# A change to a kernel

A Trainium2 kernel in raw Bass for eight cores. Each change is traced through the code before it is run; then its result is given, and at the end why.

## The inputs

From the reference program:

~~~python
D_MODEL = 1024
BATCH = 8
SEQ = 2048
DEPTH = 4
GRID_W = 64
CTX_LEN = 256
N_MIXERS = 3
Q_BLOCK = 128
ROPE_THETA = 10000.0
LN_EPS = 1e-5
RMS_EPS = 1e-6
NEG_INF = -1e30
A_HEADS = 8
A_KV_HEADS = 2
A_HEAD_DIM = 128
B_HEADS = 16
B_KV_HEADS = 4
B_HEAD_DIM = 64
WINDOW = 128
C_HEADS = 8
C_HEAD_DIM = 64
N_GROUPS = 4
EXPERTS_PER_GROUP = 8
EXPERT_FF = 512
TOP_K = 2
N_A = (DEPTH + 2) // 3
N_B = (DEPTH + 1) // 3
N_C = DEPTH // 3
DEEPNORM_ALPHA = (2.0 * DEPTH) ** 0.25
DEEPNORM_BETA = (8.0 * DEPTH) ** -0.25
kernel_name = 'hybrid_diffusion_backbone'
def setup_inputs(seed: int = 0) -> dict:
    key = jax.random.key(seed)
    ks = iter(jax.random.split(key, 32))
    D = D_MODEL
    def nrm(shape, scale):
        return jax.random.normal(next(ks), shape, jnp.float32) * scale
    a_qkv = (A_HEADS + 2 * A_KV_HEADS) * A_HEAD_DIM
    b_qkv = (B_HEADS + 2 * B_KV_HEADS) * B_HEAD_DIM
    c_qkv = 3 * 2 * C_HEADS * C_HEAD_DIM
    n_exp = N_GROUPS * EXPERTS_PER_GROUP
    return {
        'x': nrm((BATCH, SEQ, D), 1.0),
        'c': nrm((BATCH, D), 1.0),
        'ctx': nrm((BATCH, CTX_LEN, D), 1.0),
        'c_ctx': nrm((D,), 1.0),
        'w_mod': nrm((DEPTH, D, 6 * D), 0.5 * D ** -0.5),
        'b_mod': nrm((DEPTH, 6 * D), 0.02),
        'ln_gain': 1.0 + nrm((DEPTH, 2, D), 0.02),
        'ln_bias': nrm((DEPTH, 2, D), 0.02),
        'a_w_qkv': nrm((N_A, D, a_qkv), D ** -0.5),
        'a_q_gain': 1.0 + nrm((N_A, A_HEAD_DIM), 0.02),
        'a_k_gain': 1.0 + nrm((N_A, A_HEAD_DIM), 0.02),
        'a_w_o': nrm((N_A, A_HEADS * A_HEAD_DIM, D), DEEPNORM_BETA * (A_HEADS * A_HEAD_DIM) ** -0.5),
        'b_w_qkv': nrm((N_B, D, b_qkv), D ** -0.5),
        'b_sink': nrm((N_B, B_HEADS), 0.5),
        'b_w_o': nrm((N_B, B_HEADS * B_HEAD_DIM, D), DEEPNORM_BETA * (B_HEADS * B_HEAD_DIM) ** -0.5),
        'c_w_qkv': nrm((N_C, D, c_qkv), D ** -0.5),
        'c_lam_q1': nrm((N_C, C_HEAD_DIM), 0.1),
        'c_lam_k1': nrm((N_C, C_HEAD_DIM), 0.1),
        'c_lam_q2': nrm((N_C, C_HEAD_DIM), 0.1),
        'c_lam_k2': nrm((N_C, C_HEAD_DIM), 0.1),
        'c_subln_gain': 1.0 + nrm((N_C, 2 * C_HEAD_DIM), 0.02),
        'c_w_o': nrm((N_C, 2 * C_HEADS * C_HEAD_DIM, D), DEEPNORM_BETA * (2 * C_HEADS * C_HEAD_DIM) ** -0.5),
        'moe_w_group': nrm((DEPTH, D, N_GROUPS), D ** -0.5),
        'moe_b_group': nrm((DEPTH, N_GROUPS), 0.01),
        'moe_w_expert': nrm((DEPTH, D, n_exp), D ** -0.5),
        'moe_b_expert': nrm((DEPTH, n_exp), 0.01),
        'moe_w_gate': nrm((DEPTH, N_GROUPS, EXPERTS_PER_GROUP, D, EXPERT_FF), D ** -0.5),
        'moe_w_up': nrm((DEPTH, N_GROUPS, EXPERTS_PER_GROUP, D, EXPERT_FF), D ** -0.5),
        'moe_w_down': nrm((DEPTH, N_GROUPS, EXPERTS_PER_GROUP, EXPERT_FF, D), DEEPNORM_BETA * EXPERT_FF ** -0.5),
    }
~~~

## The kernel

This version passes the check below. Parts that the changes do not touch are left out, as marked.

~~~python
import contextlib
import itertools
import math
import numpy as np
import concourse.bass as bass
import concourse.mybir as mybir
from concourse.bass_utils import run_bass_kernel_spmd
F32 = mybir.dt.float32
BF16 = mybir.dt.bfloat16
I32 = mybir.dt.int32
AF = mybir.ActivationFunctionType
ALU = mybir.AluOpType
AX = mybir.AxisListType
D = 1024
SEQ = 2048
NCTX = 256
NT = SEQ + NCTX
NTILE = NT // 128
DEPTH = 4
ALPHA = (2.0 * DEPTH) ** 0.25
LN_EPS = 1e-5
RMS_EPS = 1e-6
THETA = 10000.0
ST = [(0, 512), (512, 512), (1024, 512), (1536, 512), (2048, 256)]
DMA_RING = 8
RING_OF = {"conv": 6}
def ring_len(name):
    return RING_OF.get(name, DMA_RING)
MAXB = 67
WSLOT = 12288
NSLOT = 6
CONV_US = 8.5
class _Op:
    __slots__ = ("eng", "fn", "deps", "dma", "sig", "dsem", "dval", "idx", "bg", "ring", "reg")
    def __init__(self, eng, fn, deps, dma, idx, ring):
        self.ring = ring
        self.reg = None
        self.eng = eng
        self.fn = fn
        self.deps = deps
        self.dma = dma
        self.sig = 0
        self.dsem = None
        self.dval = 0
        self.idx = idx
        self.bg = False
class Prog:
    ENGS = ("pe", "act", "dve", "pool", "sp")
    def __init__(self, nc):
        self.nc = nc
        self.ops = []
        self.last_w = {}
        self.readers = {}
        self.dma_hist = {}
        self.last_on = {}
        self.bar = {}
        self.cur = None
    def add(self, eng, fn, r=(), w=(), dma=False, bg=False, ring=None):
        deps = set()
        for b in r:
# ... lines 61 to 72 left out
        ring = ring or eng
        op = _Op(eng, fn, deps, dma, idx, ring)
        op.bg = bg
# ... lines 76 to 90 left out
        return idx
    def barrier(self):
        s = set(self.last_on.values())
        for h in self.dma_hist.values():
            s |= {d for d in h[-DMA_RING:] if not self.ops[d].bg}
        for e in self.ENGS:
            self.bar[e] = set(s) | self.bar.get(e, set())
    def pe(self, fn, r=(), w=()):
        return self.add("pe", fn, r, w)
    def act(self, fn, r=(), w=()):
        return self.add("act", fn, r, w)
    def dve(self, fn, r=(), w=()):
        return self.add("dve", fn, r, w)
    def pool(self, fn, r=(), w=()):
        return self.add("pool", fn, r, w)
    def dma(self, eng, fn, r=(), w=(), bg=False, ring=None):
        return self.add(eng, fn, r, w, dma=True, bg=bg, ring=ring)
    def emit(self):
# ... lines 109 to 121 left out
        cnt = {e: 0 for e in self.ENGS}
# ... lines 123 to 139 left out
        with contextlib.ExitStack() as es:
            csem = {e: es.enter_context(nc.semaphore("s_" + e)) for e in self.ENGS}
            dsem = {}
            for e in dcount:
                for k in range(min(ring_len(e), dcount[e])):
                    dsem[(e, k)] = es.enter_context(nc.semaphore("d_%s_%d" % (e, k)))
            block = es.enter_context(nc.Block())
            by_eng = {e: [op for op in ops if op.eng == e] for e in self.ENGS}
            def run(engname, eng):
                waited = {}
                held = {}
                def waits(deps, known):
                    for d in sorted(deps):
                        dop = ops[d]
                        if dop.dma:
                            sem, val, key = dsem[dop.dsem], dop.dval, ("d",) + dop.dsem
                        else:
                            sem, val, key = csem[dop.eng], dop.sig, ("c", dop.eng)
                        if known.get(key, 0) >= val:
                            continue
                        known[key] = val
                        eng.wait_ge(sem, val)
                def one(op, known):
                    waits([d for d in op.deps if ops[d].dma or op.dma or not (ops[d].eng == "pe" and engname == "pe")], known)
                    ins = op.fn(eng)
                    if op.dma:
                        ins.then_inc(dsem[op.dsem], 16)
                    elif op.sig:
                        ins.then_inc(csem[engname], 1)
# ... lines 169 to 199 left out
                if engname == "sp":
                    for e in self.ENGS:
                        if cnt[e] > 0 and e != "sp":
                            eng.wait_ge(csem[e], cnt[e])
                    for e in dcount:
                        if e.startswith("gx"):
# ... lines 206 to 212 left out
            def _(eng):
                run("pe", eng)
            @block.scalar
            def _(eng):
                run("act", eng)
            @block.vector
            def _(eng):
                run("dve", eng)
            @block.gpsimd
            def _(eng):
                run("pool", eng)
            @block.sync
            def _(eng):
                run("sp", eng)
def _consts():
    ident = np.eye(128, dtype=np.float32)
    def rmat(hd):
        nf = hd // 4
        R = np.zeros((128, 128), np.float32)
        for b in range(0, 128, hd):
            for ax in range(2):
                o = b + ax * 2 * nf
                for f in range(nf):
                    R[o + f, o + nf + f] = -1.0
                    R[o + nf + f, o + f] = 1.0
        return np.ascontiguousarray(R.T)
# ... lines 239 to 241 left out
        row = (t // 64).astype(np.float32)
# ... lines 243 to 272 left out
INPUT_SHAPES = {
# ... lines 274 to 284 left out
def build_nc(n_layers=DEPTH):
    nc = bass.Bass("TRN2", target_bir_lowering=False)
    I = {k: nc.dram_tensor(k, v, F32, kind="ExternalInput").ap() for k, v in INPUT_SHAPES.items()}
    out = nc.dram_tensor("out", [SEQ, D], F32, kind="ExternalOutput").ap()
    xs = nc.dram_tensor("xs_scr", [NT, D], F32, kind="Internal").ap()
    md = nc.dram_tensor("md_scr", [4, 2, 6 * D], F32, kind="Internal").ap()
    hd_ = nc.dram_tensor("h_scr", [NT, D], BF16, kind="Internal").ap()
    ys = nc.dram_tensor("y_scr", [MAXB * 128, D], F32, kind="Internal").ap()
    wc = [nc.dram_tensor("wc_scr%d" % k, [32, 128, WSLOT], BF16, kind="Internal").ap() for k in range(n_layers)]
    base = [16512]
    def alloc(name, shape, dt, off=None):
        nbytes = int(np.prod(shape[1:])) * (2 if dt == BF16 else 4)
        if off is None:
            off = base[0]
            base[0] += (nbytes + 63) // 64 * 64
        return nc.alloc_sbuf_tensor_at(name, shape, dt, offset=off)
# ... lines 301 to 306 left out
    sT = alloc("sT", [128, 8, 2], F32)
    modT = alloc("modT", [128, 8, 8], F32)
    small = alloc("small", [128, 64], F32)
    esb = alloc("esb", [128, 16], F32)
    lnp = alloc("lnp", [128, 2, D], F32)
    gb = alloc("gb", [128, 2, D], F32)
# ... lines 313 to 317 left out
    wts = alloc("wts", [128, 2, NTILE], F32)
    lst = alloc("lst", [128, MAXB], I32)
    btab = alloc("btab", [1, 68, 4], I32)
    rscr = alloc("rscr", [128, 64], F32)
    onesF = alloc("onesF", [1, 128], F32)
    W0 = base[0]
    KB = 1024
# ... lines 325 to 335 left out
    WBASE = W0
# ... lines 337 to 339 left out
    hrow = alloc("hrow", [128, 2, D], F32, W0 + 84 * KB)
# ... lines 341 to 359 left out
    assert NSLOT * WSLOT * 2 <= 144 * KB
    ohr = alloc("ohr", [128, 2 * NTILE, 128], BF16, W0 + 120 * KB)
    ohq = alloc("ohq", [128, 2 * NTILE, MAXB], BF16, W0 + 120 * KB + 9216)
    ohx = alloc("ohx", [128, 2 * NTILE, 2, MAXB], BF16, W0 + 120 * KB + 9216 + 4864)
    S = [alloc("S%d" % i, [128, 512], F32, M0 + 18 * KB + 2 * KB * i) for i in range(4)]
    hTf = alloc("hTf", [128, 8, 128], F32, M0 + 18 * KB + 2 * KB * 3)
    Ball = alloc("Ball", [128, 6, 512], BF16, M0 + 26 * KB)
    Bs = [Ball[:, i, :] for i in range(6)]
    xt = [alloc("xt%d" % i, [128, D], F32, o) for i, o in enumerate((M0 + 32 * KB, M0 + 36 * KB, W0 + 48 * KB, W0 + 52 * KB))]
    end = M0 + 40 * KB
    assert end <= 229344, end
    wm = [alloc("wm%d" % i, [128, 8, 512], F32, W0 + 16 * KB * i) for i in range(2)]
    m_sb = alloc("m_sb", [2, 6 * D], F32, W0 + 32 * KB)
    bm = alloc("bm", [2, 6 * D], F32, W0 + 56 * KB)
    psall = nc.alloc_psum_tensor("psall", [128, 4096], F32)
    ps = [psall[:, i * 512:(i + 1) * 512] for i in range(8)]
    PS = ["ps%d" % i for i in range(8)]
    P = Prog(nc)
    P.dma("sp", lambda e: e.dma_start(out=identF[:], in_=I["k_ident"]), w=["identF"])
    P.dma("pool", lambda e: e.dma_start(out=rt128[:], in_=I["k_rt128"]), w=["rt128"])
    P.dma("pool", lambda e: e.dma_start(out=rt64[:], in_=I["k_rt64"]), w=["rt64"])
    P.dve(lambda e: e.memset(ones_bf[:], 1.0), w=["ones_bf"])
    P.dve(lambda e: e.memset(onesF[:], 1.0), w=["onesF"])
    P.dma("sp", lambda e: e.dma_start(out=aux[:], in_=I["k_aux"]), w=["aux"])
    P.dma("pool", lambda e: e.dma_start(out=ltri[:], in_=I["k_aux"][:, 128:256]), w=["ltri"])
    P.dma("pool", lambda e: e.dma_start(out=identB[:], in_=I["k_ident"]), w=["identB"])
    P.dma("sp", lambda e: e.dma_start(out=cT[:, :, 0], in_=I["c"].rearrange("(c p) -> p c", p=128)), w=["cT"])
    P.dma("sp", lambda e: e.dma_start(out=cT[:, :, 1], in_=I["c_ctx"].rearrange("(c p) -> p c", p=128)), w=["cT"])
    P.act(lambda e: e.activation(out=sT[:], in_=cT[:], func=AF.Silu), r=["cT"], w=["sT"])
    cnt = 0
    for i in range(n_layers):
        for r_ in range(2):
            P.dma("sp", lambda e, i=i, r_=r_: e.dma_start(out=bm[r_:r_ + 1, :], in_=I["b_mod"][i:i + 1, :]), w=["bm"])
        for j in range(12):
            s = cnt % 2
            cnt += 1
            P.dma("sp", lambda e, i=i, j=j, s=s: e.dma_start(
                out=wm[s][:], in_=I["w_mod"][i][:, j * 512:(j + 1) * 512].rearrange("(c p) n -> p c n", p=128)),
                w=["wm%d" % s])
            pb = ps[j % 2]
            for kc in range(8):
                P.pe(lambda e, s=s, kc=kc, pb=pb: e.matmul(pb[0:2, :], lhsT=sT[:, kc, :], rhs=wm[s][:, kc, :],
                                                           start=(kc == 0), stop=(kc == 7)),
                     r=["sT", "wm%d" % s], w=[PS[j % 2]])
            P.dve(lambda e, j=j, pb=pb: e.tensor_tensor(out=m_sb[0:2, j * 512:(j + 1) * 512], in0=pb[0:2, :],
                                                        in1=bm[0:2, j * 512:(j + 1) * 512], op=ALU.add),
                  r=[PS[j % 2], "bm"], w=["m_sb"])
        P.dma("sp", lambda e, i=i: e.dma_start(out=md[i], in_=m_sb[0:2, :]), r=["m_sb"], w=["md%d" % i])
    P.barrier()
    prol = [True]
    def bcast_row(dst_ap, src_row, name, r=()):
        P.dma("sp", lambda e: e.dma_start(out=dst_ap, in_=src_row.rearrange("(o n) -> o n", o=1).broadcast_to([128, src_row.shape[0]])), r=r, w=[name])
    def load_mod(i):
        for slot, (v, row) in enumerate([(0, 0), (1, 0), (0, 1), (1, 1)]):
            P.dma("sp", lambda e, slot=slot, v=v, row=row: e.dma_start(
                out=modT[:, slot, :], in_=md[i][row, v * D:(v + 1) * D].rearrange("(c p) -> p c", p=128)),
                r=["md%d" % i], w=["modT%d" % slot])
        for slot in (1, 3):
            P.dve(lambda e, slot=slot: e.tensor_scalar(out=modT[:, slot, :], in0=modT[:, slot, :], scalar1=1.0,
                                                       scalar2=None, op0=ALU.add), r=["modT%d" % slot], w=["modT%d" % slot])
    def load_gate(i, v):
        for row in range(2):
            bcast_row(gb[:, row, :], md[i][row, v * D:(v + 1) * D], "gb%d" % row, r=["md%d" % i])
    def load_ln(i, j):
        bcast_row(lnp[:, 0, :], I["ln_gain"][i, j, :], "lnp0")
        bcast_row(lnp[:, 1, :], I["ln_bias"][i, j, :], "lnp1")
    def ln_stats(t, src, nm_src):
        o, z = 32 * (t % 2), "_%d" % (t % 2)
        st6 = rscr[:, o:o + 12].rearrange("p (a b) -> p a b", a=2)
        for h in range(2):
            P.dve(lambda e, h=h: e.bn_stats(out=st6[:, h, :], in_=src[:, h * 512:(h + 1) * 512]), r=[nm_src], w=["st6" + z])
        P.dve(lambda e: e.bn_aggr(out=rscr[:, o + 12:o + 14], in_=rscr[:, o:o + 12]), r=["st6" + z], w=["mv" + z])
        P.act(lambda e: e.activation(out=rscr[:, o + 14:o + 15], in_=rscr[:, o + 13:o + 14], func=AF.Ln, bias=small[:, 0:1], scale=1.0),
              r=["mv" + z, "small"], w=["sd" + z])
        P.act(lambda e: e.activation(out=rscr[:, o + 15:o + 16], in_=rscr[:, o + 14:o + 15], func=AF.Exp, scale=-0.5), r=["sd" + z], w=["rstd" + z])
    def ln_apply(t, src, dst, nm_src, nm_dst):
        o, z = 32 * (t % 2), "_%d" % (t % 2)
        P.dve(lambda e: e.tensor_scalar(out=rscr[:, o + 16:o + 17], in0=rscr[:, o + 12:o + 13], scalar1=rscr[:, o + 15:o + 16], scalar2=-1.0,
                                        op0=ALU.mult, op1=ALU.mult), r=["mv" + z, "rstd" + z], w=["nb" + z])
        P.act(lambda e: e.activation(out=dst, in_=src, func=AF.Identity, scale=rscr[:, o + 15:o + 16], bias=rscr[:, o + 16:o + 17]),
              r=[nm_src, "rstd" + z, "nb" + z], w=[nm_dst])
        P.pool(lambda e: e.tensor_tensor(out=dst, in0=dst, in1=lnp[:, 0, :], op=ALU.mult), r=[nm_dst, "lnp0"], w=[nm_dst])
        P.pool(lambda e: e.tensor_tensor(out=dst, in0=dst, in1=lnp[:, 1, :], op=ALU.add), r=[nm_dst, "lnp1"], w=[nm_dst])
    def build_hT_tile(src, nm_src, t, sc_slot, sh_slot, pb2):
        for c in range(8):
            pb = ps[pb2 + c // 4]
            P.pe(lambda e, c=c, pb=pb: e.transpose(out=pb[:, (c % 4) * 128:(c % 4 + 1) * 128],
                                                   in_=src[:, c * 128:(c + 1) * 128], identity=identF[:]),
                 r=[nm_src, "identF"], w=[PS[pb2 + c // 4]])
        for c in range(8):
            pb = ps[pb2 + c // 4]
            pin = pb[:, (c % 4) * 128:(c % 4 + 1) * 128]
            dst = hT[:, c, t * 128:(t + 1) * 128]
            if c < 4:
                P.act(lambda e, pin=pin, dst=dst, c=c: e.activation(out=dst, in_=pin, func=AF.Identity,
                                                                    scale=modT[:, sc_slot, c:c + 1],
                                                                    bias=modT[:, sh_slot, c:c + 1]),
                      r=[PS[pb2 + c // 4], "modT%d" % sc_slot, "modT%d" % sh_slot], w=["hT_%d_0" % t])
            else:
                P.dve(lambda e, pin=pin, dst=dst, c=c: e.tensor_scalar(out=dst, in0=pin, scalar1=modT[:, sc_slot, c:c + 1],
                                                                       scalar2=modT[:, sh_slot, c:c + 1], op0=ALU.mult,
                                                                       op1=ALU.add),
                      r=[PS[pb2 + c // 4], "modT%d" % sc_slot, "modT%d" % sh_slot], w=["hT_%d_1" % t])
    def hT_names(t0, n):
        return ["hT_%d_%d" % (t, z) for t in range(t0 // 128, (t0 + n) // 128) for z in range(2)]
    def wsrc_of(i):
        return [I["moe_w_gate"][i].rearrange("g e (p c) n -> (g e) p (c n)", c=8),
                I["moe_w_up"][i].rearrange("g e (p c) n -> (g e) p (c n)", c=8),
                I["moe_w_down"][i].rearrange("g e (p c) n -> (g e) p (c n)", c=4)]
    KCOLS = {0: 1536, 1: 1536, 2: 3072}
    wq_s = [None] + [nc.dram_tensor("wq_scr%d" % k, [128, 8 * KCOLS[k % 3]], BF16, kind="Internal").ap() for k in range(1, n_layers)]
    wo_s = [None] + [nc.dram_tensor("wo_scr%d" % k, [128, 8 * D], BF16, kind="Internal").ap() for k in range(1, n_layers)]
    cvq = []
    for i_ in range(n_layers):
        if i_:
            wi = [I["a_w_qkv"], I["b_w_qkv"], I["c_w_qkv"]][i_ % 3][i_ // 3].rearrange("(c p) n -> p c n", p=128)
            wo_i = [I["a_w_o"], I["b_w_o"], I["c_w_o"]][i_ % 3][i_ // 3].rearrange("(c p) n -> p c n", p=128)
            nk = KCOLS[i_ % 3]
            for c in range(0, 8, 2):
                cvq.append((i_ - 1, wq_s[i_][:, c * nk:(c + 2) * nk].rearrange("p (c n) -> p c n", c=2), wi[:, c:c + 2, :], "wqs%d" % i_))
            for c in range(0, 8, 4):
                cvq.append((i_ - 1, wo_s[i_][:, c * D:(c + 4) * D].rearrange("p (c n) -> p c n", c=4), wo_i[:, c:c + 4, :], "wos%d" % i_))
        for ex in range(32):
            for q in range(3):
                cvq.append((i_, wc[i_][ex][:, q * 4096:(q + 1) * 4096], wsrc_of(i_)[q][ex], "wc_%d_%d" % (i_, ex)))
    cvt = [0.0]
    def conv_one():
        _, dst, src, nm = cvq.pop(0)
        P.dma("pool", lambda e: e.dma_start(out=dst, in_=src, **({"max_dma_last_dim": 4096} if nm[1] == "c" else {})), w=[nm + "_%d" % len(cvq)], bg=True, ring="conv")
        cvn.setdefault(nm, []).append(nm + "_%d" % len(cvq))
    cvn = {}
    def conv_time(i, us):
        cvt[0] += us
        while cvt[0] >= CONV_US:
            cvt[0] -= CONV_US
            conv_some(i, 1)
    def conv_some(i, k):
        for _ in range(k):
            if cvq and cvq[0][0] <= i + 1:
                conv_one()
    def conv_flush(i):
        while cvq and cvq[0][0] <= i:
            conv_one()
    nblk = [0]
    def gather_tile(t):
        k = t % 4
        for q in range(2):
            P.dma("pool", lambda e, q=q: e.indirect_dma_start(
                out=yg[:, k, q, :], out_offset=None, in_=ys,
                in_offset=bass.IndirectOffsetOnAxis(ap=dest[:, q, t:t + 1], axis=0)),
                r=["dest"] + ["ys_%d" % b for b in range(nblk[0])], w=["yg%d_%d" % (k, q)])
    def load_x1(t):
        P.dma("sp", lambda e: e.dma_start(out=cx[t % 5][:], in_=xs[t * 128:(t + 1) * 128, :]), r=["xs_%d" % t], w=["cx%d" % (t % 5)])
    def combine_tile(t):
        k = t % 4
        row = 0 if t < 16 else 1
        if t == 0:
            for u in range(3):
                gather_tile(u)
                load_x1(u)
        if t + 3 < comb_tiles[0]:
            gather_tile(t + 3)
            load_x1(t + 3)
        y0, y1 = yg[:, k, 0, :], yg[:, k, 1, :]
        n0, n1, xn = "yg%d_0" % k, "yg%d_1" % k, "cx%d" % (t % 5)
        P.dve(lambda e: e.tensor_scalar(out=y0, in0=y0, scalar1=wts[:, 0, t:t + 1], scalar2=None, op0=ALU.mult),
              r=[n0, "wts"], w=[n0])
        P.dve(lambda e: e.scalar_tensor_tensor(out=y0, in0=y1, scalar=wts[:, 1, t:t + 1], in1=y0, op0=ALU.mult, op1=ALU.add),
              r=[n0, n1, "wts"], w=[n0])
        P.dve(lambda e: e.tensor_tensor(out=y0, in0=y0, in1=gb[:, row, :], op=ALU.mult), r=[n0, "gb%d" % row], w=[n0])
        P.dve(lambda e: e.scalar_tensor_tensor(out=cx[t % 5][:], in0=cx[t % 5][:], scalar=ALPHA, in1=y0, op0=ALU.mult, op1=ALU.add),
              r=[n0, xn], w=[xn])
    comb_tiles = [0]
    P.dve(lambda e: e.memset(small[:, 0:1], LN_EPS), w=["small"])
    P.dve(lambda e: e.memset(small[:, 1:2], RMS_EPS), w=["small"])
    def layer(i):
# ... lines 536 to 546 left out
        scale = hd ** -0.5
# ... lines 548 to 554 left out
        def x_load(t):
            if i == 0:
                src_d = I["x"][t * 128:(t + 1) * 128, :] if t < 16 else I["ctx"][(t - 16) * 128:(t - 15) * 128, :]
            else:
                src_d = xs[t * 128:(t + 1) * 128, :]
            P.dma("sp", lambda e: e.dma_start(out=xt[t % 4][:], in_=src_d), r=["xs_%d" % t], w=["xt%d" % (t % 4)])
        def p1a_a(t):
            if i == 0:
                for u in ([0, 1, 2] if t == 0 else [t + 2]):
                    if u < NTILE:
                        x_load(u)
            else:
                combine_tile(t)
                ln_stats(t, cx[t % 5][:], "cx%d" % (t % 5))
        def p1a_n(t):
            s = t % 4
            if i > 0:
                ln_apply(t, cx[t % 5][:], xt[s][:], "cx%d" % (t % 5), "xt%d" % s)
                P.dma("sp", lambda e, s=s, t=t: e.dma_start(out=xs[t * 128:(t + 1) * 128, :], in_=xt[s][:]),
                      r=["xt%d" % s], w=["xs_%d" % t])
        def p1a_b(t):
            s = t % 4
            lat = t < 16
            build_hT_tile(xt[s][:], "xt%d" % s, t, 1 if lat else 3, 0 if lat else 2, 2 * (t % 2))
        lag = 1 if i == 0 else 2
        for t in range(NTILE + lag):
            if t < NTILE:
                p1a_a(t)
            if 1 <= t < NTILE + 1:
                p1a_n(t - 1)
            if t >= lag:
                p1a_b(t - lag)
        P.barrier()
        P.dma("sp", lambda e: e.dma_start(out=cosT[:], in_=tabd[0]), w=["cosT"])
        load_gate(i, 2)
        load_ln(i, 0)
        P.dma("sp", lambda e: e.dma_start(out=wr[:, :, 0:4], in_=I["moe_w_group"][i].rearrange("(c p) n -> p c n", p=128)), w=["wr0"])
        P.dma("sp", lambda e: e.dma_start(out=wr[:, :, 4:36], in_=I["moe_w_expert"][i].rearrange("(c p) n -> p c n", p=128)), w=["wr1"])
        bcast_row(brb[:, 0:4], I["moe_b_group"][i, :], "brb0")
        bcast_row(brb[:, 4:36], I["moe_b_expert"][i, :], "brb1")
        if i + 1 < n_layers:
            load_mod(i + 1)
        P.dma("sp", lambda e: e.dma_start(out=sinT[:], in_=tabd[1]), w=["sinT"])
# ... lines 598 to 600 left out
        elif kind == 1:
            bcast_row(esb[:], I["b_sink"][0, :], "esb")
            P.act(lambda e: e.activation(out=esb[:], in_=esb[:], func=AF.Exp), r=["esb"], w=["esb"])
            P.dma("pool", lambda e: e.dma_start(out=maskb[:], in_=I["k_mask"]), w=["maskb"])
        else:
            lam_init = 0.8 - 0.6 * math.exp(-0.3 * i)
# ... lines 607 to 625 left out
        def nS():
            sidx[0] = (sidx[0] + 1) % 4
            return S[sidx[0]], "S%d" % sidx[0]
        def nB():
            bidx[0] = (bidx[0] + 1) % 6
            return Bs[bidx[0]], "B%d" % bidx[0]
        wcnt = [0]
        def load_wchunk(cols_list):
            s = wcnt[0] % 4
            wcnt[0] += 1
            for (d0, s0, n) in cols_list:
                P.dma("sp" if i else "pool", lambda e, s=s, d0=d0, s0=s0, n=n: e.dma_start(
                    out=wring[s][:, :, d0:d0 + n], in_=wqkv[:, :, s0:s0 + n]), r=cvn.get("wqs%d" % i, []),
                    w=["wring%d%s" % (s, "b" if d0 else "")])
            return wring[s], "wring%d" % s
        pcnt = [0]
        def proj_fm(wt, wnm, dstT, dst_c, dst_nm, mode):
            for (t0, n) in ST:
# ... lines 644 to 687 left out
                else:
# ... lines 689 to 701 left out
                    else:
                        P.act(lambda e, pA=pA, n=n, dst=dst: e.activation(out=dst, in_=pA[:, 0:n], func=AF.Identity), r=[nA], w=[dnm])
        def names_fm(nm, c, t0, n):
            res = []
            for (a, b) in ST:
                if a < t0 + n and t0 < a + b:
                    res.append("%s_%d_%d" % (nm, c, a))
            return res
        def plan(g):
            if kind == 0:
                ch = [([(0, (4 * g + j) * 128, 128)], qT, 4 * g + j, "qT", "A_q") for j in range(4)]
                ch.append(([(0, 1024 + g * 128, 128)], kT, 0, "kT", "A_k"))
            elif kind == 1:
                ch = [([(0, (4 * g + j) * 128, 128)], qT, 4 * g + j, "qT", "rope") for j in range(4)]
                ch += [([(0, 1024 + (2 * g + j) * 64, 64), (64, 1024 + (2 * g + j) * 64, 64)], kT, j, "kT", "rope") for j in range(2)]
            else:
                ch = [([(0, (4 * g + j) * 128, 128)], qT, 4 * g + j, "qT", "rope") for j in range(4)]
                ch += [([(0, 1024 + (4 * g + j) * 128, 128)], kT, j, "kT", "rope") for j in range(4)]
            return ch
        vcols, vsrc0, vstep = ((128, 1280, 128), (128, 1280, 128), (512, 2048, 512))[kind]
        def load_wv(g):
            vsrc = vsrc0 + g * vstep
            P.dma("sp" if i else "pool", lambda e: e.dma_start(
                out=wv[:, :, 0:vcols], in_=wqkv[:, :, vsrc:vsrc + vcols]), r=cvn.get("wqs%d" % i, []), w=["wv"])
        ahead = [load_wchunk(c[0]) for c in plan(0)[0:3]]
        for g in range(2):
# ... lines 728 to 757 left out
            def attend(groups, qk_fn, pv_fn, z_on, n, obanks, zbank, out_fn, us):
                conv_time(i, us)
                G = len(groups)
# ... lines 761 to 815 left out
                        def out_fn(h=h, t0=t0, n=n, ob=ob, zb=zb, qn=qn):
                            rz, rzn = nS()
                            P.act(lambda e: e.activation(out=rz[64:128, 0:n], in_=ps[zb][64:128, 0:n], func=AF.Identity), r=[PS[zb] + "_1"], w=[rzn])
                            P.dve(lambda e: e.tensor_tensor(out=rz[0:64, 0:n], in0=ps[zb][0:64, 0:n], in1=rz[64:128, 0:n], op=ALU.add),
                                  r=[PS[zb] + "_0", rzn], w=[rzn])
                            P.act(lambda e: e.activation(out=rz[0:64, 0:n], in_=rz[0:64, 0:n], func=AF.Ln), r=[rzn], w=[rzn])
                            P.act(lambda e: e.activation(out=rz[0:64, 0:n], in_=rz[0:64, 0:n], func=AF.Exp, scale=-1.0), r=[rzn], w=[rzn])
                            for u in range(2):
                                P.dve(lambda e, u=u: e.tensor_tensor(out=qT[64 * u:64 * u + 64, h, t0:t0 + n], in0=ps[ob][64 * u:64 * u + 64, 0:n],
                                                                     in1=rz[0:64, 0:n], op=ALU.mult), r=[PS[ob], rzn], w=[qn])
# ... lines 826 to 845 left out
                        def out_fn(qc=qc, t0=t0, n=n, obs=obs, qn=qn):
                            for m in range(2):
                                h = 2 * qc + m
                                ph = 64 * m
                                zs, zsn = nS()
                                P.act(lambda e, m=m, h=h, zs=zs: e.activation(out=zs[64:128, 0:n], in_=ps[obs[m]][64:128, 0:n], func=AF.Ln,
                                                                              bias=esb[64:128, h:h + 1], scale=1.0), r=[PS[obs[m]], "esb"], w=[zsn])
                                P.act(lambda e, zs=zs: e.activation(out=zs[64:128, 0:n], in_=zs[64:128, 0:n], func=AF.Exp, scale=-1.0), r=[zsn], w=[zsn])
                                P.dve(lambda e, m=m, ph=ph, zs=zs: e.tensor_tensor(out=qT[ph:ph + 64, qc, t0:t0 + n], in0=ps[obs[m]][0:64, 0:n],
                                                                                   in1=zs[64:128, 0:n], op=ALU.mult), r=[PS[obs[m]], zsn], w=[qn])
# ... lines 856 to 918 left out
        def p3_a(t):
# ... lines 920 to 927 left out
            for half in range(2):
                py, pyn = ps[half], PS[half]
                for c in range(8):
                    P.pe(lambda e, c=c, py=py, t=t, half=half: e.matmul(py[:], lhsT=qT[:, c, t * 128:(t + 1) * 128],
                                                                         rhs=w_o[:, c, half * 512:(half + 1) * 512],
                                                                         start=(c == 0), stop=(c == 7)),
                         r=["w_o"] + qn, w=[pyn])
                tb, tbn = S[half], "S%d" % half
                P.dve(lambda e, tb=tb, py=py, half=half, lat=lat: e.tensor_tensor(out=tb[:], in0=py[:], in1=gb[:, 0 if lat else 1, half * 512:(half + 1) * 512],
                                                                                   op=ALU.mult), r=[pyn, "gb%d" % (0 if lat else 1)], w=[tbn])
                P.dve(lambda e, tb=tb, t=t, half=half, s=s: e.scalar_tensor_tensor(out=xr[t % 4][:, half * 512:(half + 1) * 512],
                                                                                    in0=xt[s][:, half * 512:(half + 1) * 512], scalar=ALPHA,
                                                                                    in1=tb[:], op0=ALU.mult, op1=ALU.add),
                      r=[tbn, "xt%d" % s], w=["xr%d" % (t % 4)])
        def p3_ln(t):
            nm = "xr%d" % (t % 4)
            ln_apply(t, xr[t % 4][:], xr[t % 4][:], nm, nm)
            P.dma("sp", lambda e: e.dma_start(out=xs[t * 128:(t + 1) * 128, :], in_=xr[t % 4][:]), r=[nm], w=["xs_%d" % t])
        def load_hrow(row):
            for q, v in ((0, 4), (1, 3)):
                P.dma("sp", lambda e, q=q, v=v: e.dma_start(
                    out=hrow[:, q, :], in_=md[i][row, v * D:(v + 1) * D].rearrange("(o n) -> o n", o=1).broadcast_to([128, D])),
                    r=["md%d" % i], w=["hrow%d" % q])
        def load_static(ex):
            P.dma("sp", lambda e: e.dma_start(out=wbuf[:, ex * WSLOT:(ex + 1) * WSLOT], in_=wc[i][ex]), r=cvn["wc_%d_%d" % (i, ex)], w=["Ws%d" % ex], bg=True, ring="wld")
        load_hrow(0)
        for ex in range(2):
            load_static(ex)
        def p3_b(t):
            k = t % 2
            if t == 16:
                load_hrow(1)
            P.dve(lambda e: e.scalar_tensor_tensor(out=hF[k][:], in0=hrow[:, 0, :], scalar=1.0, in1=xr[t % 4][:], op0=ALU.add, op1=ALU.mult),
                  r=["hrow0", "xr%d" % (t % 4)], w=["hF%d" % k])
            P.dve(lambda e: e.tensor_tensor(out=hF[k][:], in0=hF[k][:], in1=hrow[:, 1, :], op=ALU.add),
                  r=["hrow1", "hF%d" % k], w=["hF%d" % k])
            P.act(lambda e: e.activation(out=hB[k][:], in_=hF[k][:].rearrange("p (k c) -> p c k", c=8), func=AF.Identity),
                  r=["hF%d" % k], w=["hB%d" % k])
            P.dma("sp", lambda e: e.dma_start(out=hd_[t * 128:(t + 1) * 128, :], in_=hB[k][:].rearrange("p c k -> p (c k)")),
                  r=["hB%d" % k], w=["hd_%d" % t])
            pb2 = 2 + 2 * k
            for c in range(8):
                pb = ps[pb2 + c // 4]
# ... lines 971 to 991 left out
        NB = MAXB if need_ctx else 63
# ... lines 993 to 1005 left out
    def route(T, NB):
        A = [x[:, 0:T, :] for x in rA]
        B = [x[:, 0:T] for x in rB]
        R = ["rt"]
        def dv(fn, r=(), w=()):
            P.dve(fn, r=R + list(r), w=R + list(w))
        def tt(out, a, b, op, r=(), w=()):
            dv(lambda e: e.tensor_tensor(out=out, in0=a, in1=b, op=op), r, w)
        def red(out, a, op):
            dv(lambda e: e.tensor_reduce(out=out, in_=a, axis=AX.X, op=op))
        def b3(x, n):
            return x.unsqueeze(2).broadcast_to([128, T, n])
        def row3(x, n):
            return x.unsqueeze(1).broadcast_to([128, T, n])
        G = Lall[:, 0:T, 0:4]
# ... lines 1021 to 1023 left out
        tt(g1, G, b3(gmax, 4), ALU.subtract, w=["ge"])
# ... lines 1025 to 1043 left out
        tt(dl_, m2, m1, ALU.subtract, w=["dl_"])
# ... lines 1045 to 1071 left out
        tt(Pre, Pre, Rk, ALU.add, r=["Rk"])
# ... lines 1073 to 1126 left out
    def moe(NB, li):
        preg = {}
        i_of = [li]
        def free_vals(e, vals):
            vc = e.get_value_cache()
            for x in vals:
                h = vc.lookup(x)
                if h is not None:
                    e.free_register(h.val)
        def drop(e, v, k):
            a = v + k if k else v
            free_vals(e, ([a] if k else []) + [a * 2, a * 2 + WBASE])
        def dmm(e, out_ap, lhsT, v, k, start, stop):
            ins = e.matmul(out_ap, lhsT=lhsT, rhs=wbuf[:, bass.ds(v + k, 512)], start=start, stop=stop)
            drop(e, v, k)
            return ins
        def gath(j):
            k = j % 4
            P.dma("pool", lambda e: e.indirect_dma_start(out=xg[k][:], out_offset=None, in_=hd_,
                                                         in_offset=bass.IndirectOffsetOnAxis(ap=lst[:, j:j + 1], axis=0)),
                  r=["lst"] + ["hd_%d" % t for t in range(comb_tiles[0])], w=["xg%d_%d" % (li, k)], bg=True, ring="gx%d" % li)
        def wload(j):
            def go(e):
                if "r" not in preg:
                    preg["r"] = [e.alloc_register("wl%d_%d" % (z, li)) for z in range(3)]
                e.reg_load(preg["r"], btab[0:1, j, 0:3])
                ve, vf, vs = (e.snap(preg["r"][0], min_val=0, max_val=31), e.snap(preg["r"][1], min_val=0, max_val=1),
                              e.snap(preg["r"][2], min_val=0, max_val=(NSLOT - 1) * WSLOT))
                src = wc[li][bass.ds(ve, 1)].rearrange("o p n -> (o p) n")
                ins = e.dma_start(out=wbuf[:, bass.ds(vs, WSLOT)], in_=src, cond=vf)
                drop(e, vs, 0)
                x = src.offset
                free_vals(e, [x, x * vf, x * vf + vf, x * vf + vf + -1, (x * vf + vf + -1) * 2, ve, vf, vs])
                return ins
            P.dma("sp", go, r=["btab"] + [z for ex in range(32) for z in cvn["wc_%d_%d" % (li, ex)]], w=["Wt%d" % j, "Bk%d" % (j - NSLOT)], bg=True, ring="wld")
        def stA(j):
            k, x = j % 4, j % 2
            for c in range(8):
                P.pe(lambda e, c=c: e.transpose(out=ps[6].bitcast(BF16)[:, c * 128:(c + 1) * 128], in_=xg[k][:, c * 128:(c + 1) * 128], identity=identB[:]),
                     r=["xg%d_%d" % (li, k), "identB"], w=[PS[6]])
            src = ps[6].bitcast(BF16)
            if P.cur is None:
                P.act(lambda e: e.activation(out=xT[x][:].rearrange("p c n -> p (c n)"), in_=src, func=AF.Identity), r=[PS[6]], w=["xT%d" % x])
            else:
                P.dve(lambda e: e.tensor_copy(out=xT[x][:].rearrange("p c n -> p (c n)"), in_=src), r=[PS[6]], w=["xT%d" % x])
        def stB(j):
            x = j % 2
            deps = ["Ws%d" % ex for ex in range(min(j + 1, NSLOT))] + (["Wt%d" % j] if j >= NSLOT else [])
            for q in range(2):
                pb, pn = ps[2 * q + x], PS[2 * q + x]
                for c in range(8):
                    def f(e, q=q, c=c, pb=pb):
                        if q == 0 and c == 0:
                            if "p" not in preg:
                                preg["p"] = [e.alloc_register("ws%d_%d" % (z, li)) for z in range(3)]
                                preg["pv"] = {}
                            r = preg["p"][j % 3]
                            if j % 3 in preg["pv"]:
                                e.free_register(preg["pv"][j % 3].val)
                            e.reg_load(r, btab[0:1, j, 2:3])
                            preg["pv"][j % 3] = e.snap(r, min_val=0, max_val=(NSLOT - 1) * WSLOT)
                        v = preg["pv"][j % 3]
                        return dmm(e, pb[:], xT[x][:, c, :], v, q * 4096 + c * 512, c == 0, c == 7)
# ... lines 1190 to 1194 left out
        def stC(j):
            x = j % 2
            pt = ps[7].bitcast(BF16)
            for c in range(4):
                P.pe(lambda e, c=c: e.transpose(out=pt[:, c * 128:(c + 1) * 128], in_=hid[x][:, c, :], identity=identB[:]),
                     r=["hid%d" % x, "identB"], w=[PS[7]])
            P.dve(lambda e: e.tensor_copy(out=hidT[x][:].rearrange("p c n -> p (c n)"), in_=pt[:, 0:512]), r=[PS[7]], w=["hidT%d" % x])
        def stD(j):
            x = j % 2
            for half in range(2):
                pb, pn = ps[4 + half], PS[4 + half]
                for c in range(4):
                    def f(e, c=c, pb=pb, half=half):
                        v = preg["pv"][j % 3]
                        return dmm(e, pb[:], hidT[x][:, c, :], v, 8192 + c * 1024 + half * 512, c == 0, c == 3)
# ... lines 1210 to 1217 left out
        def at(blk, fn):
            P.cur = (str(li), blk, btab[0:1, 0, 3:4], btw[0]) if blk >= minb else None
            fn(blk)
# ... lines 1221 to 1236 left out
        P.cur = None
# ... lines 1238 to 1250 left out
_CONSTS = None
def kernel(**inputs):
    global _CONSTS
    if _CONSTS is None:
        _CONSTS = _consts()
# ... lines 1256 to 1260 left out
        src = _CONSTS[k] if k.startswith("k_") else inputs[k]
# ... lines 1262 to 1272 left out
~~~

## The check

Each version is built for the chip and then run in the instruction-level simulator with its race detector on. The run must end, and the outputs must be finite and agree with the reference within bounds. A version can fail by a data race, a semaphore race, a deadlock, NaN or inf, wrong values, a read of memory that it has not written, or a refusal by the build. The simulator fills memory that was never written with NaN and refuses most reads of bytes that still belong to an earlier tile. The race detector takes semaphore waits and drains, with what follows from them, as order. Queue order serves between TensorE's matmuls and transposes, except in the row-tile case below; on another engine it does not order a compute instruction's write after an earlier compute instruction's read, whatever the distance. It also counts as data races, when nothing orders them, two engines on one PSUM bank and 32-partition quadrant, reads included; two matmuls from different row tiles of one tiling mode into one bank and quadrant; and two Pool instructions in which different Q7 cores both read or both write the same 16 partitions, the cores being counted from each operand's start partition. A wait on an engine's compute instruction covers its earlier compute instructions. Most reads of SBUF or PSUM bytes last written under another tensor's name are refused, padding included.

## Change 1, to the kernel above

~~~diff
--- before.py
+++ after.py
@@ -368,9 +368,9 @@
     xt = [alloc("xt%d" % i, [128, D], F32, o) for i, o in enumerate((M0 + 32 * KB, M0 + 36 * KB, W0 + 48 * KB, W0 + 52 * KB))]
     end = M0 + 40 * KB
     assert end <= 229344, end
-    wm = [alloc("wm%d" % i, [128, 8, 512], F32, W0 + 16 * KB * i) for i in range(2)]
-    m_sb = alloc("m_sb", [2, 6 * D], F32, W0 + 32 * KB)
-    bm = alloc("bm", [2, 6 * D], F32, W0 + 56 * KB)
+    wm = [alloc("wm%d" % i, [128, 8, 512], F32, W0 + o * KB) for i, o in enumerate((20, 56, 0, 108, 124))]
+    m_sb = [alloc("m_sb%d" % i, [2, 512], F32, W0 + 36 * KB + 2 * KB * i) for i in range(4)]
+    bm = [alloc("bm%d" % i, [2, 512], F32, W0 + (44, 46, 140, 142)[i] * KB) for i in range(4)]
     psall = nc.alloc_psum_tensor("psall", [128, 4096], F32)
     ps = [psall[:, i * 512:(i + 1) * 512] for i in range(8)]
     PS = ["ps%d" % i for i in range(8)]
@@ -386,26 +386,41 @@
     P.dma("sp", lambda e: e.dma_start(out=cT[:, :, 0], in_=I["c"].rearrange("(c p) -> p c", p=128)), w=["cT"])
     P.dma("sp", lambda e: e.dma_start(out=cT[:, :, 1], in_=I["c_ctx"].rearrange("(c p) -> p c", p=128)), w=["cT"])
     P.act(lambda e: e.activation(out=sT[:], in_=cT[:], func=AF.Silu), r=["cT"], w=["sT"])
-    cnt = 0
-    for i in range(n_layers):
-        for r_ in range(2):
-            P.dma("sp", lambda e, i=i, r_=r_: e.dma_start(out=bm[r_:r_ + 1, :], in_=I["b_mod"][i:i + 1, :]), w=["bm"])
-        for j in range(12):
-            s = cnt % 2
-            cnt += 1
-            P.dma("sp", lambda e, i=i, j=j, s=s: e.dma_start(
-                out=wm[s][:], in_=I["w_mod"][i][:, j * 512:(j + 1) * 512].rearrange("(c p) n -> p c n", p=128)),
-                w=["wm%d" % s])
-            pb = ps[j % 2]
+    class ModRun:
+        def __init__(self, chunks, bufs):
+            self.q, self.bufs, self.loaded, self.done = list(chunks), bufs, 0, 0
+            self.fill()
+        def fill(self):
+            while self.loaded < len(self.q) and self.loaded < self.done + len(self.bufs):
+                i, j = self.q[self.loaded]
+                b = self.bufs[self.loaded % len(self.bufs)]
+                z = mcnt[0] % 4
+                mcnt[0] += 1
+                mz[(i, j)] = z
+                P.dma("sp", lambda e: e.dma_start(
+                    out=wm[b][:], in_=I["w_mod"][i][:, j * 512:(j + 1) * 512].rearrange("(c p) n -> p c n", p=128)), w=["wm%d" % b])
+                self.loaded += 1
+        def step(self):
+            if self.done >= len(self.q):
+                return
+            self.fill()
+            i, j = self.q[self.done]
+            b = self.bufs[self.done % len(self.bufs)]
+            z = mz[(i, j)]
+            pb, pn = ps[4 + j % 2], PS[4 + j % 2]
+            P.dma("sp", lambda e: e.dma_start(out=bm[z][:], in_=I["b_mod"][i:i + 1, j * 512:(j + 1) * 512].broadcast_to([2, 512])), w=["bm%d" % z])
             for kc in range(8):
-                P.pe(lambda e, s=s, kc=kc, pb=pb: e.matmul(pb[0:2, :], lhsT=sT[:, kc, :], rhs=wm[s][:, kc, :],
-                                                           start=(kc == 0), stop=(kc == 7)),
-                     r=["sT", "wm%d" % s], w=[PS[j % 2]])
-            P.dve(lambda e, j=j, pb=pb: e.tensor_tensor(out=m_sb[0:2, j * 512:(j + 1) * 512], in0=pb[0:2, :],
-                                                        in1=bm[0:2, j * 512:(j + 1) * 512], op=ALU.add),
-                  r=[PS[j % 2], "bm"], w=["m_sb"])
-        P.dma("sp", lambda e, i=i: e.dma_start(out=md[i], in_=m_sb[0:2, :]), r=["m_sb"], w=["md%d" % i])
-    P.barrier()
+                P.pe(lambda e, kc=kc: e.matmul(pb[0:2, :], lhsT=sT[:, kc, :], rhs=wm[b][:, kc, :], start=(kc == 0), stop=(kc == 7)),
+                     r=["sT", "wm%d" % b], w=[pn])
+            P.dve(lambda e: e.tensor_tensor(out=m_sb[z][:], in0=pb[0:2, :], in1=bm[z][:], op=ALU.add), r=[pn, "bm%d" % z], w=["m_sb%d" % z])
+            P.dma("sp", lambda e: e.dma_start(out=md[i][:, j * 512:(j + 1) * 512], in_=m_sb[z][:]), r=["m_sb%d" % z], w=["md%d_%d" % (i, j)])
+            self.done += 1
+    mcnt, mz = [0], {}
+    def mdn(i, v):
+        return ["md%d_%d" % (i, 2 * v), "md%d_%d" % (i, 2 * v + 1)]
+    mods = ModRun([(k, j) for k in range(min(2, n_layers)) for j in range(12)], [0, 1, 2, 3, 4])
+    for _ in range(4):
+        mods.step()
     prol = [True]
     def bcast_row(dst_ap, src_row, name, r=()):
         P.dma("sp", lambda e: e.dma_start(out=dst_ap, in_=src_row.rearrange("(o n) -> o n", o=1).broadcast_to([128, src_row.shape[0]])), r=r, w=[name])
@@ -413,13 +428,13 @@
         for slot, (v, row) in enumerate([(0, 0), (1, 0), (0, 1), (1, 1)]):
             P.dma("sp", lambda e, slot=slot, v=v, row=row: e.dma_start(
                 out=modT[:, slot, :], in_=md[i][row, v * D:(v + 1) * D].rearrange("(c p) -> p c", p=128)),
-                r=["md%d" % i], w=["modT%d" % slot])
+                r=mdn(i, v), w=["modT%d" % slot])
         for slot in (1, 3):
             P.dve(lambda e, slot=slot: e.tensor_scalar(out=modT[:, slot, :], in0=modT[:, slot, :], scalar1=1.0,
                                                        scalar2=None, op0=ALU.add), r=["modT%d" % slot], w=["modT%d" % slot])
     def load_gate(i, v):
         for row in range(2):
-            bcast_row(gb[:, row, :], md[i][row, v * D:(v + 1) * D], "gb%d" % row, r=["md%d" % i])
+            bcast_row(gb[:, row, :], md[i][row, v * D:(v + 1) * D], "gb%d" % row, r=mdn(i, v))
     def load_ln(i, j):
         bcast_row(lnp[:, 0, :], I["ln_gain"][i, j, :], "lnp0")
         bcast_row(lnp[:, 1, :], I["ln_bias"][i, j, :], "lnp1")
@@ -434,13 +449,11 @@
         P.act(lambda e: e.activation(out=rscr[:, o + 15:o + 16], in_=rscr[:, o + 14:o + 15], func=AF.Exp, scale=-0.5), r=["sd" + z], w=["rstd" + z])
     def ln_apply(t, src, dst, nm_src, nm_dst):
         o, z = 32 * (t % 2), "_%d" % (t % 2)
-        P.dve(lambda e: e.tensor_scalar(out=rscr[:, o + 16:o + 17], in0=rscr[:, o + 12:o + 13], scalar1=rscr[:, o + 15:o + 16], scalar2=-1.0,
-                                        op0=ALU.mult, op1=ALU.mult), r=["mv" + z, "rstd" + z], w=["nb" + z])
-        P.act(lambda e: e.activation(out=dst, in_=src, func=AF.Identity, scale=rscr[:, o + 15:o + 16], bias=rscr[:, o + 16:o + 17]),
-              r=[nm_src, "rstd" + z, "nb" + z], w=[nm_dst])
-        P.pool(lambda e: e.tensor_tensor(out=dst, in0=dst, in1=lnp[:, 0, :], op=ALU.mult), r=[nm_dst, "lnp0"], w=[nm_dst])
-        P.pool(lambda e: e.tensor_tensor(out=dst, in0=dst, in1=lnp[:, 1, :], op=ALU.add), r=[nm_dst, "lnp1"], w=[nm_dst])
-    def build_hT_tile(src, nm_src, t, sc_slot, sh_slot, pb2):
+        P.dve(lambda e: e.scalar_tensor_tensor(out=dst, in0=src, scalar=rscr[:, o + 12:o + 13], in1=lnp[:, 0, :],
+                                               op0=ALU.subtract, op1=ALU.mult), r=[nm_src, "mv" + z, "lnp0"], w=[nm_dst])
+        P.dve(lambda e: e.scalar_tensor_tensor(out=dst, in0=dst, scalar=rscr[:, o + 15:o + 16], in1=lnp[:, 1, :],
+                                               op0=ALU.mult, op1=ALU.add), r=[nm_dst, "rstd" + z, "lnp1"], w=[nm_dst])
+    def build_hT_tile(src, nm_src, t, sc_slot, sh_slot, pb2, n_act):
         for c in range(8):
             pb = ps[pb2 + c // 4]
             P.pe(lambda e, c=c, pb=pb: e.transpose(out=pb[:, (c % 4) * 128:(c % 4 + 1) * 128],
@@ -450,16 +463,16 @@
             pb = ps[pb2 + c // 4]
             pin = pb[:, (c % 4) * 128:(c % 4 + 1) * 128]
             dst = hT[:, c, t * 128:(t + 1) * 128]
-            if c < 4:
+            if c < n_act:
                 P.act(lambda e, pin=pin, dst=dst, c=c: e.activation(out=dst, in_=pin, func=AF.Identity,
                                                                     scale=modT[:, sc_slot, c:c + 1],
                                                                     bias=modT[:, sh_slot, c:c + 1]),
-                      r=[PS[pb2 + c // 4], "modT%d" % sc_slot, "modT%d" % sh_slot], w=["hT_%d_0" % t])
+                      r=[PS[pb2 + c // 4], "modT%d" % sc_slot, "modT%d" % sh_slot], w=["hT_%d_%d" % (t, c // 4)])
             else:
                 P.dve(lambda e, pin=pin, dst=dst, c=c: e.tensor_scalar(out=dst, in0=pin, scalar1=modT[:, sc_slot, c:c + 1],
                                                                        scalar2=modT[:, sh_slot, c:c + 1], op0=ALU.mult,
                                                                        op1=ALU.add),
-                      r=[PS[pb2 + c // 4], "modT%d" % sc_slot, "modT%d" % sh_slot], w=["hT_%d_1" % t])
+                      r=[PS[pb2 + c // 4], "modT%d" % sc_slot, "modT%d" % sh_slot], w=["hT_%d_%d" % (t, c // 4)])
     def hT_names(t0, n):
         return ["hT_%d_%d" % (t, z) for t in range(t0 // 128, (t0 + n) // 128) for z in range(2)]
     def wsrc_of(i):
@@ -485,7 +498,7 @@
     cvt = [0.0]
     def conv_one():
         _, dst, src, nm = cvq.pop(0)
-        P.dma("pool", lambda e: e.dma_start(out=dst, in_=src, **({"max_dma_last_dim": 4096} if nm[1] == "c" else {})), w=[nm + "_%d" % len(cvq)], bg=True, ring="conv")
+        P.dma("pool", lambda e: e.dma_start(out=dst, in_=src), w=[nm + "_%d" % len(cvq)], bg=True, ring="conv")
         cvn.setdefault(nm, []).append(nm + "_%d" % len(cvq))
     cvn = {}
     def conv_time(i, us):
@@ -522,8 +535,7 @@
             load_x1(t + 3)
         y0, y1 = yg[:, k, 0, :], yg[:, k, 1, :]
         n0, n1, xn = "yg%d_0" % k, "yg%d_1" % k, "cx%d" % (t % 5)
-        P.dve(lambda e: e.tensor_scalar(out=y0, in0=y0, scalar1=wts[:, 0, t:t + 1], scalar2=None, op0=ALU.mult),
-              r=[n0, "wts"], w=[n0])
+        P.act(lambda e: e.activation(out=y0, in_=y0, func=AF.Identity, scale=wts[:, 0, t:t + 1]), r=[n0, "wts"], w=[n0])
         P.dve(lambda e: e.scalar_tensor_tensor(out=y0, in0=y1, scalar=wts[:, 1, t:t + 1], in1=y0, op0=ALU.mult, op1=ALU.add),
               r=[n0, n1, "wts"], w=[n0])
         P.dve(lambda e: e.tensor_tensor(out=y0, in0=y0, in1=gb[:, row, :], op=ALU.mult), r=[n0, "gb%d" % row], w=[n0])
@@ -575,15 +587,20 @@
         def p1a_b(t):
             s = t % 4
             lat = t < 16
-            build_hT_tile(xt[s][:], "xt%d" % s, t, 1 if lat else 3, 0 if lat else 2, 2 * (t % 2))
+            build_hT_tile(xt[s][:], "xt%d" % s, t, 1 if lat else 3, 0 if lat else 2, 2 * (t % 2), 4 if i == 0 else 8)
+        run = mods if i == 0 else ModRun([(i + 1, j) for j in range(12 if 1 <= i < n_layers - 1 else 0)], [0, 1])
         lag = 1 if i == 0 else 2
         for t in range(NTILE + lag):
+            if i == 0 or t >= 2:
+                run.step()
             if t < NTILE:
                 p1a_a(t)
             if 1 <= t < NTILE + 1:
                 p1a_n(t - 1)
             if t >= lag:
                 p1a_b(t - lag)
+        while run.done < len(run.q):
+            run.step()
         P.barrier()
         P.dma("sp", lambda e: e.dma_start(out=cosT[:], in_=tabd[0]), w=["cosT"])
         load_gate(i, 2)
@@ -947,7 +964,7 @@
             for q, v in ((0, 4), (1, 3)):
                 P.dma("sp", lambda e, q=q, v=v: e.dma_start(
                     out=hrow[:, q, :], in_=md[i][row, v * D:(v + 1) * D].rearrange("(o n) -> o n", o=1).broadcast_to([128, D])),
-                    r=["md%d" % i], w=["hrow%d" % q])
+                    r=mdn(i, v), w=["hrow%d" % q])
         def load_static(ex):
             P.dma("sp", lambda e: e.dma_start(out=wbuf[:, ex * WSLOT:(ex + 1) * WSLOT], in_=wc[i][ex]), r=cvn["wc_%d_%d" % (i, ex)], w=["Ws%d" % ex], bg=True, ring="wld")
         load_hrow(0)
~~~

### Trace

1. The hunks, in order.
 - Allocations: `wm` becomes five 16 KiB buffers at W0+20, 56, 0, 108 and 124 KiB. `m_sb` becomes four 2 KiB buffers at W0+36 to 44. `bm` becomes four at W0+44, 46, 140 and 142.
 - Prologue: the modulation loop and the `P.barrier()` after it go. `ModRun` (`fill`, `step`), `mcnt`, `mz`, `mdn` and `mods` come in, with four steps run at once on PSUM banks 4 and 5.
 - `load_mod`, `load_gate` and `load_hrow`: the read names become `mdn(i, v)`.
 - `ln_apply`: one DVE, one ACT and two Pool operations become two DVE `scalar_tensor_tensor`.
 - `build_hT_tile`: `n_act` chooses the ACT/DVE split, and the names go by `c // 4`.
 - `conv_one`: `max_dma_last_dim` is dropped.
 - `combine_tile`: the first scaling moves from DVE to ACT.
 - Phase 1a: `run.step()` in the tile loop, a drain loop after it, and a new `ModRun` for each later layer.

2. Addresses of the new buffers, in KiB from W0: wm2 0-16, wm0 20-36, m_sb 36-44, bm0/1 44-48, xt2/xt3 48-56, wm1 56-72, wm3 108-124, wm4 124-140, bm2/3 140-144. These do not overlap each other or the printed `xt`. The places of `hT`, `yg` and `cx` are in lines left out, so their overlap with these cannot be formed.

3. When is a traced function run? `P.dma` passes `fn` to `add`, which stores it in `_Op(eng, fn, deps, dma, idx, ring)`. The printed call is in `emit`: `ins = op.fn(eng)`. That happens after the whole program has been traced. A name that a lambda takes from an enclosing frame is therefore looked up at emission. The replaced loop bound its names by `i=i, j=j, s=s`.

4. `step` under that rule: `i, j, b, z, pb, pn` are locals assigned once per call, and each call has its own frame. The lambdas of one step keep their own values, and `kc` is bound by `kc=kc`. These are right.

5. `fill` under that rule: the lambda is
 `lambda e: e.dma_start(out=wm[b][:], in_=I["w_mod"][i][:, j * 512:(j + 1) * 512]...)`
 and it binds nothing. It sits in a `while` loop that reassigns `i, j` and `b` in one frame. Does any call go round more than once? `__init__` calls `self.fill()` with `loaded = 0`, `done = 0` and five buffers. The condition `self.loaded < self.done + len(self.bufs)` lets five trips through:
 - trip 0: (i, j) = (0, 0), b = 0, declared `w=["wm0"]`;
 - trip 1: (0, 1), b = 1, declared wm1;
 - trip 2: (0, 2), b = 2, declared wm2;
 - trip 3: (0, 3), b = 3, declared wm3;
 - trip 4: (0, 4), b = 4, declared wm4.
 The frame ends with i = 0, j = 4, b = 4. At emission all five DMAs load columns 2048 to 2559 of `w_mod[0]` into `wm[4]`, at W0+124 to 140 KiB. The `w=` strings were evaluated on the spot, so the dependency names still say wm0 to wm4.

6. Does anything order these five writes of the same bytes? The tracker sees five different names, and none of the five reads a buffer. Ring order is the remaining candidate. The sp ring has eight semaphores (`DMA_RING = 8`). Before these stand four sp DMAs: identF, aux and two for cT. The five loads are therefore numbers 4 to 8 of the ring, and number 8 shares a semaphore with number 0, which is identF and not one of the five. Lines of `add` are left out, but a reuse rule of that ring would reach eight back, and these five lie within a span of five. The Trainium skill's DMA page says that DMAs sharing an engine or queue are not ordered in completion; only a wait on the earlier one's semaphore orders them. No such wait follows from the printed names. The second DMA is an unordered write over the first, and so are the rest.

7. What does the first matmul read? Step 0 takes `b = self.bufs[0]` = 0 and multiplies `sT` by `wm[0]`, after waiting for the DMA declared as wm0. That DMA wrote `wm[4]`. No prologue line printed writes W0+20 to 36 KiB before it, so `wm[0]` is unwritten there and would read as NaN or be refused. The same holds for steps 1, 2 and 3 with `wm[1]`, `wm[2]` and `wm[3]`. This is a second, later consequence of the same closure.

8. Later `fill` calls: step 0 calls `fill` with loaded = 5 and done = 0, so no trip. Step 1 has done = 1, so one trip loads (0, 5) into b = 0, rightly. At 24 chunks the loop ends. In layers 1 and 2 the constructor makes two trips with buffers [0, 1], so both go to wm[1], again under two names.

9. Completeness of md: four early steps write md0_0 to md0_3, which serve `mdn(0, 0)` and `mdn(0, 1)` for `load_mod(0)`. Layer 0 makes 19 loop steps, reaching 23, and the drain loop makes the 24th. Layers 1 and 2 have 18 steps for 12 chunks. Names and counts close.

10. Banks: the hT transposes use `2 * (t % 2)` and the next bank, so banks 0 to 3. Modulation uses 4 and 5. No shared bank during phase 1a.

11. `ln_apply`: (src - mean) * gain, then times rstd plus bias, equals the old formula. Its inputs are SBUF tensors with `[128, 1]` scalars starting at partition 0, so quadrants agree. The reads name mv, rstd, lnp0 and lnp1.

12. `build_hT_tile`: with `n_act` 4 or 8, each bank's four chunks are read by one engine, and names `c // 4` match `hT_names`. The `combine_tile` ACT scaling is in place on `y0`, named n0, with a per-partition scale; legal. In `conv_one`, a source row of a wc conversion is 4096 fp32 values, 16 KiB, and the cast stays on the Pool queue, as the Trainium skill's DMA page requires.

13. Weighing: the late-bound `b, i, j` in `fill` is certain on every schedule. Its first effect is several DMAs in flight writing the same bytes of `wm[4]` without a wait between them, issued before the first modulation matmul. The unwritten `wm[0]` follows at that matmul. The forecast is a data race between the first weight loads; the unwritten read is the alternative if the write overlap is not reported first.

Verdict before the run: it fails with a data race (chance of passing: 2 in 100).

### Result

The version read memory that it had not written, or went out of bounds.

~~~text
RuntimeError: Attempt to read data for sbuf tensor wm0_162 (id: 125) accessed memory that's uninitialized
~~~

## Trying a fix

Steps 5 and 7 found it: `wm0_162` is `wm[0]`, left unwritten because `fill`'s lambda reads the final `b = 4`. Binding `i`, `j` and `b` per trip also cures the shared writes. No other printed lambda of the change outlives such a reassignment.

~~~diff
--- before.py
+++ after.py
@@ -398,5 +398,5 @@
                 mcnt[0] += 1
                 mz[(i, j)] = z
-                P.dma("sp", lambda e: e.dma_start(
+                P.dma("sp", lambda e, i=i, j=j, b=b: e.dma_start(
                     out=wm[b][:], in_=I["w_mod"][i][:, j * 512:(j + 1) * 512].rearrange("(c p) n -> p c n", p=128)), w=["wm%d" % b])
                 self.loaded += 1
~~~

Each load now keeps its own columns and buffer, so the bytes written agree with the declared names wm0 to wm4, and the tracker's waits cover reuse. The patch adds no operation, semaphore or byte. What remains is the rest of change 1, which the early stop hid: the places of `hT`, `yg` and `cx` are left out, and an overlap with the new buffers could show now. The gaps in the layout make that less likely. Chance of passing: 85 in 100.

The patched version passed the check.

The run confirms that binding `i`, `j` and `b` on each trip was all the check needed. This cures the fault: it adds no order and gives up no part of the change. The forecast's layout risk was a guess at left-out lines. The pass shows no overlap that the check reports, but no hunk was tested alone, and the patched version was not run on a chip.

## Why change 1 failed

The rule comes from the code: a lambda is called at `ins = op.fn(eng)`, after tracing, and then sees, for each name that it does not bind, the last value in the frame that made it, while its `w=` names were fixed when it was queued. Before the change the defaults `i=i, j=j, s=s` kept the two in step.

A chip would be harmed as well (not run): the code never loads chunk 0's weights, so its modulation would use leftover SBUF bytes.

The trace in hindsight. Step 13 went wrong. Steps 3, 5 and 7 had the cause, but step 13 put first "several DMAs in flight writing the same bytes of `wm[4]`". It forecast that the check would report this overlap of writes before the read, and kept the read only as the alternative. The check as stated says what counts as order, but not that writes queued on one engine are reported ahead of a failing read. The Trainium skill's DMA page does leave such writes unordered in completion, as step 6 says. Step 13 also missed that, by step 5, all five carry the same columns to the same bytes, so on a chip (not run) their order alone would not change the values. The message neither confirms nor denies the overlap, because the run stopped on the read.

Step 7 was the surer ground: no printed load reaches `wm[0]` before the first matmul on any schedule, and the wait on the name wm0 cannot help. In the patched version these loads no longer overlap, since `b=b` sends the five to five separate buffers. The counts in steps 5, 8 and 9 recount correctly.

To carry over. When a lambda is queued for a later call, check that it binds every name it uses that its frame reassigns before that call, because dependency names evaluated at once can look right while the deferred address is wrong. Where one such slip causes both overlapping writes and a buffer not filled before it is read, weigh the certain unwritten read against an overlap whose reporting the check does not settle.
